# A change to a kernel

A Trainium2 kernel in raw Bass. Each change is traced through the code before it is run; then its result is given, and at the end why.

## The inputs

From the reference program:

~~~python
D_MODEL = 1024
BATCH = 1
SEQ = 256
DEPTH = 1
DEC_BATCH = 1
DEC_SEQ = 1024
PAST_LEN = 128
N_ATTN_HEADS = 8
N_KV_HEADS = 2
ATTN_HEAD_DIM = 64
WINDOW = 128
ATTN_BLOCK = 128
ROPE_THETA = 10000.0
N_GLA_HEADS = 4
GLA_KEY_DIM = 64
GLA_VALUE_DIM = 128
GLA_GATE_RANK = 16
GLA_GATE_NORMALIZER = 16.0
GLA_CHUNK = 64
D_FF = 2816
EPS = 1e-6
ATTN_Q = N_ATTN_HEADS * ATTN_HEAD_DIM
ATTN_KV = N_KV_HEADS * ATTN_HEAD_DIM
GLA_QK = N_GLA_HEADS * GLA_KEY_DIM
GLA_V = N_GLA_HEADS * GLA_VALUE_DIM
MIX_WIDTH = ATTN_Q + GLA_V
IN_SPLIT_OFFSETS = [ATTN_Q, ATTN_Q + ATTN_KV, ATTN_Q + 2 * ATTN_KV, ATTN_Q + 2 * ATTN_KV + GLA_QK, ATTN_Q + 2 * ATTN_KV + 2 * GLA_QK, ATTN_Q + 2 * ATTN_KV + 2 * GLA_QK + GLA_V, ATTN_Q + 2 * ATTN_KV + 2 * GLA_QK + 2 * GLA_V, ATTN_Q + 2 * ATTN_KV + 2 * GLA_QK + 2 * GLA_V + GLA_GATE_RANK]
IN_PROJ_WIDTH = ATTN_Q + 2 * ATTN_KV + 2 * GLA_QK + 2 * GLA_V + 2 * GLA_GATE_RANK
kernel_name = 'hymba_swa_gla_macaron_encoder'
def setup_inputs(seed: int = 0) -> dict:
    key = jax.random.key(seed)
    ks = jax.random.split(key, 24)
    f32 = jnp.float32
    def w(k, shape, fan_in):
        return jax.random.normal(k, shape, f32) * (fan_in ** -0.5)
    def gain(k, shape):
        return 1.0 + 0.01 * jax.random.normal(k, shape, f32)
    return {
        'x_prompt': jax.random.normal(ks[0], (BATCH, SEQ, D_MODEL), f32),
        'x_sample': jax.random.normal(ks[1], (DEC_BATCH, DEC_SEQ, D_MODEL), f32),
        'norm_ffn1': gain(ks[2], (DEPTH, D_MODEL)),
        'w_ffn1_gate': w(ks[3], (DEPTH, D_MODEL, D_FF), D_MODEL),
        'w_ffn1_up': w(ks[4], (DEPTH, D_MODEL, D_FF), D_MODEL),
        'w_ffn1_down': w(ks[5], (DEPTH, D_FF, D_MODEL), D_FF),
        'norm_mix': gain(ks[6], (DEPTH, D_MODEL)),
        'w_in': w(ks[7], (DEPTH, D_MODEL, IN_PROJ_WIDTH), D_MODEL),
        'attn_sink': 0.5 * jax.random.normal(ks[8], (DEPTH, N_ATTN_HEADS), f32),
        'w_gla_decay_fwd': w(ks[9], (DEPTH, GLA_GATE_RANK, GLA_QK), GLA_GATE_RANK),
        'b_gla_decay_fwd': 0.1 * jax.random.normal(ks[10], (DEPTH, GLA_QK), f32),
        'w_gla_decay_bwd': w(ks[11], (DEPTH, GLA_GATE_RANK, GLA_QK), GLA_GATE_RANK),
        'b_gla_decay_bwd': 0.1 * jax.random.normal(ks[12], (DEPTH, GLA_QK), f32),
        'gla_out_norm': gain(ks[13], (DEPTH, GLA_VALUE_DIM)),
        'w_out': w(ks[14], (DEPTH, MIX_WIDTH, D_MODEL), MIX_WIDTH),
        'norm_ffn2': gain(ks[15], (DEPTH, D_MODEL)),
        'w_ffn2_gate': w(ks[16], (DEPTH, D_MODEL, D_FF), D_MODEL),
        'w_ffn2_up': w(ks[17], (DEPTH, D_MODEL, D_FF), D_MODEL),
        'w_ffn2_down': w(ks[18], (DEPTH, D_FF, D_MODEL), D_FF),
        'norm_final': gain(ks[19], (D_MODEL,)),
    }
def setup_inputs(seed=0):
    import zlib
    import numpy as np
    out = dict(_drawn_inputs(seed))
    spreads = {}
    factors = {'norm_ffn1': 8.0,
     'norm_mix': 6.739,
     'attn_sink': 8.0,
     'b_gla_decay_fwd': 4.622,
     'b_gla_decay_bwd': 4.784,
     'gla_out_norm': 8.0,
     'norm_ffn2': 8.0,
     'norm_final': 5.676}
    for name, (base, spread) in spreads.items():
        noise = np.random.default_rng([zlib.crc32(name.encode()), seed]).standard_normal(out[name].shape)
        drawn = base * np.exp(spread * noise) if base else spread * noise
        out[name] = __import__('jax').numpy.asarray(drawn.astype(out[name].dtype))
    for name, factor in factors.items():
        out[name] = (out[name] * factor).astype(out[name].dtype)
    return out
~~~

## The kernel

This version passes the check below. Parts that the changes do not touch are left out, as marked.

~~~python
from contextlib import ExitStack
import concourse.bass as bass
import numpy as np
from concourse import mybir
F32 = mybir.dt.float32
F32R = mybir.dt.float32r
BF16 = mybir.dt.bfloat16
ALU = mybir.AluOpType
ACT = mybir.ActivationFunctionType
AX = mybir.AxisListType
P = 128
D_MODEL = 1024
KT = D_MODEL // P
SEQS = (256, 1024)
TOK = sum(SEQS)
TT = TOK // P
# ... lines 17 to 19 left out
NCH = len(CHUNKS)
EPS = 1e-6
HEADS, KV, HD = 8, 2, 64
HPG = HEADS // KV
GLA_HEADS, DK, DV, RANK = 4, 64, 128, 16
# ... lines 25 to 31 left out
ROW_GV = ROW_GK + GLA_HEADS * DK
ROW_GG = ROW_GV + GLA_HEADS * DV
ROW_R = ROW_GG + GLA_HEADS * DV
IN_W = ROW_R + 2 * RANK
# ... lines 36 to 50 stand in the diff
U_FFN2 = U_OUT + KT
U_END = U_FFN2 + 6 * GROUPS
# ... lines 53 to 58 stand in the diff
def build(nc, x_prompt, x_sample, norm_ffn1, w_ffn1_gate, w_ffn1_up, w_ffn1_down, norm_mix, w_in, attn_sink,
          w_gla_decay_fwd, b_gla_decay_fwd, w_gla_decay_bwd, b_gla_decay_bwd, gla_out_norm, w_out, norm_ffn2,
          w_ffn2_gate, w_ffn2_up, w_ffn2_down, norm_final, c_ident, c_cos, c_sin, c_window, c_gla_masks, c_reset,
          y_prompt, y_sample, proj, x_mid, o_mid):
    ctx = ExitStack()
    with ctx:
        def sb(name, shape, dt=F32, scope=ctx):
            return scope.enter_context(nc.sbuf_tensor(name, shape, dt))
# ... lines 67 to 78 left out
        sinks = sb("sinks", [P, HEADS])
# ... lines 80 to 89 stand in the diff
            hid_hi = sb("hid_hi", [P, 2, TOK], F32R, s)
# ... lines 91 to 98 left out
        with ExitStack() as s:
# ... lines 100 to 106 left out
            kT = sb("kT", [P, TOK], scope=s)
            vN = sb("vN", [P, TT, P], scope=s)
            q_raw = sb("q_raw", [P, TOK], scope=s)
        with ExitStack() as s:
            k_in = sb("k_in", [P, TOK], scope=s)
            k_out = sb("k_out", [P, TOK], scope=s)
            gla_tmp = sb("gla_tmp", [P, TOK], scope=s)
# ... lines 114 to 119 left out
            stage = [sb(f"stage{j}", [P, 512], scope=s) for j in range(2)]
# ... lines 121 to 126 stand in the diff
        with ExitStack() as s:
            cos = sb("cos", [P, TOK], scope=s)
            sin = sb("sin", [P, TOK], scope=s)
            q_sw = sb("q_sw", [P, TOK], scope=s)
            q_rot = [sb("q_rot0", [P, TOK], scope=s)]
# ... lines 132 to 140 left out
        with ExitStack() as s:
            q_e = [sb(f"q_e{j}", [P, TOK], scope=s) for j in range(2)]
# ... lines 143 to 148 left out
        with ExitStack() as s:
            h_hi = sb("h_hi", [P, KT, TOK], F32R, s)
            h_lo = sb("h_lo", [P, KT, TOK], F32R, s)
        h2_hi[0] = sb("h2_hi0", [P, 4, TOK], F32R)
# ... lines 153 to 159 stand in the diff
            return (x2a, x2b)[t // 5][:, t % 5, :]
# ... lines 161 to 164 left out
        ps = ctx.enter_context(nc.psum_tensor("ps", [P, 8, 512], F32))
# ... lines 166 to 189 left out
        def named(prefix, names):
            return {k: sem(f"{prefix}_{k}") for k in names.split()}
        norm_names = "sum mean root scaled turned hi lo"
        N1, NM, N2 = (named(n, norm_names) for n in ("norm_ffn1", "norm_mix", "norm_ffn2"))
        NF = named("norm_final", "sum mean root scaled")
        A1, A2 = (named(n, "gate up silu prod hid_hi hid_lo down added") for n in ("ffn1", "ffn2"))
        O = named("out", "down added")
# ... lines 197 to 209 stand in the diff
        y_stored = sem("y_stored")
# ... lines 211 to 231 left out
        def row_unit(w, row, rows=P):
# ... lines 233 to 238 left out
        IN_COL = {"ak": ROW_AK, "av": ROW_AV, "gk0": ROW_GK, "gk1": ROW_GK + P, "gq0": ROW_GQ, "gq1": ROW_GQ + P,
# ... lines 240 to 255 left out
        def _(sp):
# ... lines 257 to 266 left out
            def load_in(w):
                name = IN_ORDER[w]
                if name == "r":
                    load_unit(U_IN, col_unit(w_in, ROW_R, 2 * RANK), 2 * RANK)
                elif name[:2] == "aq":
                    j = int(name[2])
                    load_to(U_IN + w, lambda raw: [(raw[:, :, e * HD:(e + 1) * HD],
                                                    col_unit(w_in, (j + PAIRS * e) * HD, HD)) for e in range(2)])
                else:
                    load_unit(U_IN + w, col_unit(w_in, IN_COL[name]))
            def load_out(j):
                if j < PAIRS:
                    load_to(U_OUT + j, lambda raw: [(raw[e * HD:(e + 1) * HD, :, :],
                                                     row_unit(w_out, (j + PAIRS * e) * HD, HD)) for e in range(2)])
                else:
                    load_unit(U_OUT + j, row_unit(w_out, j * P))
# ... lines 283 to 306 left out
            for w in range(3):
                load_in(w)
            for t in range(TT):
                sp.wait_ge(A1["added"], 2 * TT * (GROUPS - 1) + 2 * t + 2)
                sp.dma_start(x_mid[t * P:(t + 1) * P, :], x_tile(0, t)).then_inc(x_spilled, 16)
# ... lines 312 to 317 stand in the diff
            for half, (wd, bd) in enumerate(((w_gla_decay_fwd, b_gla_decay_fwd), (w_gla_decay_bwd, b_gla_decay_bwd))):
                to = slice(half * DK, (half + 1) * DK)
                sp.dma_start(w_dec[2 * RANK:2 * RANK + 1, :, to], bd.rearrange("a (h d) -> a h d", d=DK)
                             ).then_inc(G["w_ld"], 16)
# ... lines 322 to 339 left out
            def load_gk(h):
                if h:
                    sp.wait_ge(G["qe"], h)
                    sp.wait_ge(G["decay"], 2 * h)
                wait_stored(f"gk{h // 2}")
                for half in range(2):
                    sp.dma_start(gla_tmp[half * DK:(half + 1) * DK, :], proj[h * DK + ROW_GK:(h + 1) * DK + ROW_GK, :]
                                 ).then_inc(G["tmp_ld"], 16)
# ... lines 348 to 367 left out
            def load_v(h):
                sp.wait_ge(G["vT"], NCH * h)
                wait_stored(f"gv{h}")
                sp.dma_start(gvT[:, :], proj[h * DV + ROW_GV:(h + 1) * DV + ROW_GV, :]).then_inc(G["v_ld"], 16)
# ... lines 372 to 383 left out
            swap(0, IN["ak"], kT)
            load_in(7)
            swap(1, IN["aq0"], q_rot[0])
            load_in(8)
# ... lines 388 to 399 stand in the diff
            load_k_in(0)
            load_k_out(0)
# ... lines 402 to 416 stand in the diff
                c0, n = CHUNKS[c]
                src = o_mid[:, 2 * p * P:(2 * p + 2) * P, c0:c0 + n].rearrange("s (k p) n -> s p k n", p=P)
                for e, to in enumerate((h2_hi[0], h2_lo[0])):
                    sp.dma_start(to[:, 2 * p:2 * p + 2, c0:c0 + n].bitcast(F32), src[e]).then_inc(at_ld[p][c], 16)
            def load_x_back(t):
                sp.dma_start(x_tile(2, t), x_mid[t * P:(t + 1) * P, :]).then_inc(x_loaded[t], 16)
            def gla_loads(i):
                h, k = gla_place(i)
                if k == 0 and 1 <= h < GLA_HEADS - 1:
                    load_q(h + 1)
                if k == 1 and 0 <= h < GLA_HEADS - 1:
                    load_e(h + 1)
                if k == 2 and h >= 0:
                    load_gate(h)
                if k == 3 and h + 2 < GLA_HEADS:
                    load_v(h + 2)
                if k == 4 and 0 <= h < GLA_HEADS - 2:
                    load_gk(h + 2)
                if k == 5 and h + 2 < GLA_HEADS:
                    load_k_out(h + 2)
                if k == 6 and h >= 1:
# ... lines 438 to 473 stand in the diff
                sp.wait_ge(gn["lo_stored"], 16 * (h + 1))
                for e, to in enumerate((h2_hi[1], h2_lo[1])):
                    sp.dma_start(to[:, h, :].bitcast(F32), o_mid[e][rows, :]).then_inc(go_ld[h], 16)
            sp.wait_ge(G["o"], NCH * GLA_HEADS)
# ... lines 478 to 495 left out
        def _(pool):
# ... lines 497 to 499 left out
            def split_lo(unit):
                raw, slot = unit % RAW, w_slot(unit)
                pool.wait_ge(w_hi_ready, unit + 1)
                nc.gpsimd.tensor_tensor(w_lo[slot][:, :, :], w_raw[raw][:, :, :], w_hi[slot][:, :, :].bitcast(F32),
                                        ALU.subtract).then_inc(w_lo_ready, 1)
# ... lines 505 to 518 left out
            split_lo(2)
            root(0, 8)
            root(0, 9)
            for u in range(3, U_IN + 2):
# ... lines 523 to 566 stand in the diff
                nc.gpsimd.tensor_tensor(go[:, :], go[:, :], gg[:, :], ALU.mult).then_inc(gn["gated"], 1)
            def gla_root(h):
                r = grs[:, h % 2, :]
                pool.wait_ge(gn["mean"], h + 1)
# ... lines 571 to 602 stand in the diff
            for t in range(TT):
# ... lines 604 to 609 left out
        def _(act):
# ... lines 611 to 619 left out
            def turned_hi(n, t, bank):
                N = NORMS[n]
                for half in range(2):
                    act.wait_ge(N["turned"], 2 * t + half + 1)
                    nc.scalar.copy(act_hi(n, half)[:, :, t * P:(t + 1) * P],
# ... lines 625 to 631 stand in the diff
                nc.scalar.activation(silu[s % 2][:, 0:n], ps[:, GU + 2 * (s % 2), 0:n], ACT.Silu).then_inc(A["silu"], 1)
                act.wait_ge(A["prod"], s + 1)
                nc.scalar.activation(hid_hi[:, t, c0:c0 + n], prod[s % 2][:, 0:n], ACT.Copy).then_inc(A["hid_hi"], 1)
# ... lines 635 to 677 left out
            def split_in(w):
                act.wait_ge(in_done, NCH * (w - 2))
                split_hi(U_IN + w)
            to_tile = {"ak": kT, "av": q_raw, "aq0": q_rot[0], "aq1": q_raw, "aq2": q_raw, "aq3": q_raw}
            def move(w, c):
                name = IN_ORDER[w]
                c0, n = CHUNKS[c]
                bank = D_BANK(w, c)
                act.wait_ge(in_done, NCH * w + c + 1)
                if w == 0:
                    nc.scalar.copy(rT[0:2 * RANK, c0:c0 + n], ps[0:2 * RANK, bank, 0:n]).then_inc(in_moved, 1)
                elif name in to_tile:
                    nc.scalar.copy(to_tile[name][:, c0:c0 + n], ps[:, bank, 0:n]).then_inc(in_moved, 1)
                else:
                    m = stage_at(w, c)
                    if m >= 2:
                        act.wait_ge(in_stored[m % 2], 16 * (m // 2))
                    to, of = stage[m % 2][:, 0:n], ps[:, bank, 0:n]
                    if name[:2] == "gg":
                        nc.scalar.activation(to, of, ACT.Silu).then_inc(in_moved, 1)
                    elif name[:2] == "gq":
                        nc.scalar.activation(to, of, ACT.Copy, scale=DK ** -0.5).then_inc(in_moved, 1)
                    else:
                        nc.scalar.copy(to, of).then_inc(in_moved, 1)
                    row = IN_COL[name]
                    act.wait_ge(in_moved, NCH * w + c + 1)
                    act.dma_start(proj[row:row + P, c0:c0 + n], to).then_inc(in_stored[m % 2], 16)
# ... lines 705 to 715 left out
            def gate_out(h):
                z, t, b = gla_z[h % 2], gla_t[h % 2], gla_b[h % 2]
                act.wait_ge(G["scan"], 2 * h + 2)
                nc.scalar.activation(t[:, :], b[:, :], ACT.Exp, scale=1.0 / GATE_NORM).then_inc(G["decays"], 1)
                act.wait_ge(G["diff"], 2 * h + 2)
                nc.scalar.activation(z[:, :], z[:, :], ACT.Exp, scale=1.0 / GATE_NORM).then_inc(G["decays"], 1)
                act.wait_ge(G["decays"], 3 * h + 1)
                nc.scalar.activation(b[:, :], b[:, :], ACT.Exp, scale=-1.0 / GATE_NORM).then_inc(G["decays"], 1)
                act.wait_ge(G["decays"], 3 * (h + 1))
                for e, decay in enumerate((t, b, z)):
                    row = ROW_E + (3 * h + e) * P
                    act.dma_start(proj[row:row + P, :], decay[:, :]).then_inc(e_stored[h], 16)
# ... lines 728 to 745 left out
            move(3, 0)
            move(3, 1)
# ... lines 748 to 761 stand in the diff
                    act.wait_ge(T["turned"], n - 1)
                    if n >= 3:
                        act.wait_ge(T["pv"], n - 2)
                    nc.scalar.copy(probsT[:, 0, 0:hi - lo, :],
                                   ps[:, PT, 0:(hi - lo) * P].rearrange("p (j q) -> p j q", q=P)).then_inc(T["pT_act"], 1)
# ... lines 767 to 783 left out
# ... lines 784 to 798 stand in the diff
                        split_in(w + 2)
                    if j in (1, 3, 4):
                        c = (1, 3, 4).index(j)
# ... lines 802 to 807 left out
            def turned(h, name, done, to):
# ... lines 809 to 849 left out
            def gla_step(i):
# ... lines 851 to 865 left out
                if h >= 0 and k == (5 if h == GLA_HEADS - 1 else 7):
# ... lines 867 to 873 stand in the diff
                if j in (1, 3, 4):
                    move(w, (1, 3, 4).index(j))
# ... lines 876 to 889 stand in the diff
# ... lines 890 to 907 left out
        def _(dve):
# ... lines 909 to 919 left out
            def turned_lo(n, t, bank):
                N = NORMS[n]
                for half in range(2):
                    ts = slice(t * P, (t + 1) * P)
                    dve.wait_ge(N["hi"], 2 * t + half + 1)
                    v.tensor_tensor(act_lo(n, half)[:, :, ts], ps[:, bank + half, :].rearrange("p (k n) -> p k n", k=4),
# ... lines 926 to 932 stand in the diff
                    dve.wait_ge(A["hid_hi"], s - 1)
                v.tensor_tensor(prod[s % 2][:, 0:n], silu[s % 2][:, 0:n], ps[:, GU + 2 * (s % 2) + 1, 0:n], ALU.mult
                                ).then_inc(A["prod"], 1)
                dve.wait_ge(A["hid_hi"], s + 1)
                v.tensor_tensor(hid_lo[:, t, c0:c0 + n], prod[s % 2][:, 0:n], hid_hi[:, t, c0:c0 + n].bitcast(F32),
                                ALU.subtract).then_inc(A["hid_lo"], 1)
            def add(A, n, i, t, by, bank):
# ... lines 940 to 973 left out
            for i in range(1, GROUPS):
                ffn_group(A1, 0, i)
            add_norm(1, A1, 0, GROUPS - 1, 0.5)
            dve.wait_ge(A1["down"], 2 * TT * GROUPS)
# ... lines 978 to 985 stand in the diff
                if h >= 2:
                    dve.wait_ge(e_stored[h - 2], 48)
                dve.wait_ge(G["soft"], SOFT * (h + 1))
# ... lines 989 to 992 left out
                v.tensor_tensor_scan(b[fw, :], reset[fw, :], z[fw, :], 0.0, ALU.mult, ALU.add).then_inc(G["scan"], 1)
                v.tensor_tensor_scan(b[bw, ::-1], reset[bw, ::-1], z[bw, ::-1], 0.0, ALU.mult, ALU.add
                                     ).then_inc(G["scan"], 1)
                dve.wait_ge(G["scan"], 2 * h + 2)
                for rows, edge in ((fw, C - 1), (bw, 0)):
                    bc = b[rows, :].rearrange("p (n c) -> p n c", c=C)
# ... lines 999 to 1022 stand in the diff
            def attend(n):
                if 1 <= n < UNITS + 1:
                    normalise(n - 1)
                if 2 <= n < UNITS + 2:
                    lo, hi = key_blocks((n - 2) % TT)
                    dve.wait_ge(T["turned"], n - 1)
                    if n >= 3:
# ... lines 1030 to 1047 stand in the diff
                        g = NCH * j + b // 4
                        c0, m = CHUNKS[b // 4]
                        dve.wait_ge(T["o_hi"], g + 1)
# ... lines 1051 to 1057 stand in the diff
                c0, n = CHUNKS[c]
                t0, t1 = c0 // P, (c0 + n) // P
                if h >= 2:
                    dve.wait_ge(G["o"], NCH * (h - 1))
                dve.wait_ge(G["scores"], NCH * h + c + 1)
                back = ps[:, 1, 0:n].rearrange("p (t i) -> p t i", i=P)
                for d, out in ((0, a[:, t0:t1, :]), (1, back)):
                    v.tensor_tensor(out, ps[:, d, 0:n].rearrange("p (t i) -> p t i", i=P),
                                    masks[:, d:d + 1, :].to_broadcast([P, t1 - t0, P]), ALU.mult
# ... lines 1067 to 1072 stand in the diff
                dve.wait_ge(G["u"], h + 1)
# ... lines 1074 to 1080 left out
            def carry(h, part):
                before = len(steps) * h
                for m in range(part * PER_SLICE, (part + 1) * PER_SLICE):
                    way, n = steps[m]
                    rows, to = (fw, n + 1) if way == "fw" else (bw, n - 1)
# ... lines 1086 to 1094 left out
            def scaled(h, c):
                c0, n = CHUNKS[c]
                o = go[:, c0:c0 + n]
                dve.wait_ge(gn["spread"], NCH * h + c + 1)
                dve.wait_ge(gn["gated"], h + 1)
                v.scalar_tensor_tensor(out=o, in0=o, scalar=gla_gain[:, 0:1], in1=ps[:, GN, 0:n],
                                       op0=ALU.mult, op1=ALU.mult).then_inc(gn["scaled"], 1)
            def keep_lo(h):
                dve.wait_ge(gn["hi"], h + 1)
                v.tensor_tensor(go[:, :].bitcast(F32R), go[:, :], go_hi[:, :].bitcast(F32), ALU.subtract
                                ).then_inc(gn["lo"], 1)
            def gla_step(i):
# ... lines 1107 to 1127 stand in the diff
                    dve.wait_ge(T["norm"], 2 * UNITS)
                    dve.wait_ge(T["turned"], UNITS)
                    dve.wait_ge(T["pT_act"], UNITS)
                if i == 3:
                    dve.wait_ge(T["lo_stored"], 16 * NCH * PAIRS)
# ... lines 1133 to 1143 stand in the diff
                if i < GSTEPS:
# ... lines 1145 to 1158 left out
        def _(pe):
            mm = nc.tensor.matmul
            def mm3(out, wslot, wk, rhs_hi, rhs_lo, first, last, width=P):
                hi, lo = w_hi[wslot][:, wk, 0:width], w_lo[wslot][:, wk, 0:width]
# ... lines 1163 to 1165 left out
            def turn_x(n, t, bank):
                N = NORMS[n]
                pe.wait_ge(N["scaled"], t + 1)
                for half in range(2):
                    for k in range(4):
                        last = nc.tensor.transpose(ps[:, bank + half, k * P:(k + 1) * P],
                                                   xs[t % 2][:, (4 * half + k) * P:(4 * half + k + 1) * P], ident[:, :])
# ... lines 1173 to 1181 stand in the diff
                    pe.wait_ge(A["prod"], s - 1)
                for half, name in enumerate(("gate", "up")):
# ... lines 1184 to 1190 left out
            def down(A, t, bank, hi, lo, units, before=None):
                for half in range(2):
                    if before:
                        before(half)
                    for f in range(2):
# ... lines 1196 to 1200 left out
                        mm(o, hi(f, t), wl, start=False, stop=False)
                        last = mm(o, lo(f, t), wh, start=False, stop=f == 1)
                    last.then_inc(A["down"], 1)
# ... lines 1204 to 1211 stand in the diff
                down(A, t, DN + 2 * (t % 2), lambda f, t: hid_hi[:, f, t * P:(t + 1) * P],
                     lambda f, t: hid_lo[:, f, t * P:(t + 1) * P], base + 6 * i + 4)
            def ffn_group(A, n, base, i, first=0):
# ... lines 1215 to 1261 left out
            def in_chunk(w, c):
                for j, (at, k0, k1) in enumerate(SUB):
                    if at == c:
                        in_slice(w, j)
# ... lines 1266 to 1292 left out
            pe.wait_ge(in_moved, NCH * (IN["av"] + 1))
            pe.wait_ge(G["log"], NCH * 3)
            for c, (c0, n) in enumerate(CHUNKS):
# ... lines 1296 to 1305 stand in the diff
                if 3 <= n < UNITS + 3:
                    b = (n - 3) % TT
                    lo, hi = key_blocks(b)
# ... lines 1309 to 1318 left out
                if 2 <= n < UNITS + 2:
                    lo, hi = key_blocks((n - 2) % TT)
# ... lines 1321 to 1429 left out
            def gla_step(i):
# ... lines 1431 to 1449 left out
                    spread(h, k - 8)
# ... lines 1451 to 1457 stand in the diff
                gla_step(i)
            def out_half(p, t, half):
                m = 2 * (TT * p + t) + half
                if m < 2:
                    pe.wait_ge(in_moved, NCH * N_IN - half)
                else:
                    pe.wait_ge(O["added"], m - 1)
            def o_hi_of(p):
# ... lines 1466 to 1473 stand in the diff
                    if t * P == c0:
                        pe.wait_ge(at_ld[p][c], 32)
                down(O, t, D, o_hi_of(p), o_lo_of(p), U_OUT + 2 * p, lambda half: out_half(p, t, half))
# ... lines 1477 to 1505 left out
    cos = np.concatenate([np.cos(ang), np.cos(ang)]).astype(np.float32)
    sin = np.concatenate([-np.sin(ang), np.sin(ang)]).astype(np.float32)
    q, k = np.arange(P)[:, None], np.arange(P)[None, :]
    window = np.stack([np.where(k >= q, 0.0, NEG), np.where(k <= q, 0.0, NEG)], 1).astype(np.float32)
    j, i = np.arange(P)[:, None], np.arange(P)[None, :]
    same = j // C == i // C
    masks = np.stack([same & (i >= j), same & (i < j)]).astype(np.float32)
# ... lines 1513 to 1537 left out
~~~

## The check

Each version is built for the chip and then run in the instruction-level simulator with its race detector on. The run must end, and the outputs must be finite and agree with the reference within bounds. A version can fail by a data race, a semaphore race, a deadlock, NaN or inf, wrong values, a read of memory that it has not written, or a refusal by the build. The simulator fills memory that was never written with NaN and refuses most reads of bytes that still belong to an earlier tile. The race detector takes semaphore waits and drains, with what follows from them, as order. Queue order serves between TensorE's matmuls and transposes, except in the row-tile case below; on another engine it does not order a compute instruction's write after an earlier compute instruction's read, whatever the distance. It also counts as data races, when nothing orders them, two engines on one PSUM bank and 32-partition quadrant, reads included; two matmuls from different row tiles of one tiling mode into one bank and quadrant; and two Pool instructions in which different Q7 cores both read or both write the same 16 partitions, the cores being counted from each operand's start partition. A wait on an engine's compute instruction covers its earlier compute instructions. Most reads of SBUF or PSUM bytes last written under another tensor's name are refused, padding included.

## Change 1, to the kernel above

~~~diff
--- before.py
+++ after.py
@@ -36,15 +36,18 @@
 IN_TILES = IN_W // P
 ROW_E = IN_TILES * P
 RAW, SPLIT = 3, 4
-SLICES = ((0, 256), (256, 512), (768, 512))
+FIRST_SLICES = ((0, 256), (256, 512), (768, 512))
+EVEN_SLICES = ((0, 432), (432, 424), (856, 424))
 HALF = D_MODEL // 2
 NEG = -1e30
-IN_ORDER = ("r", "ak", "av", "aq0", "aq1",
-            "gk0", "aq2", "gq0", "aq3", "gv0", "gv1", "gk1", "gq1",
-            "gv2", "gv3", "gg0", "gg1", "gg2", "gg3")
-W_TICK = 5
-W_GLA = 13
+IN_ORDER = ("r", "ak", "av", "aq0", "aq1", "gk0",
+            "gq0", "aq2", "gv0", "aq3", "gv1", "gk1", "gq1", "gv2",
+            "gv3", "gg0", "gg1", "gg2", "gg3")
+W_TICK = 6
+W_GLA = 14
 N_IN = len(IN_ORDER)
+P2_SLICES = 5 * (N_IN - W_GLA)
+P3_SLICES = P2_SLICES + 2 * TT
 SUB = ((0, 0, 4), (0, 4, 8), (1, 0, 4), (1, 4, 8), (2, 0, 8))
 U_IN = 6 * GROUPS
 U_OUT = U_IN + N_IN
@@ -53,6 +56,8 @@
 PAIRS = HEADS // 2
 UNITS = PAIRS * TT
 GSTEPS = 43
+def slices(early):
+    return FIRST_SLICES if early else EVEN_SLICES
 def key_blocks(b):
     lo, hi = (0, SEQS[0] // P) if b < SEQS[0] // P else (SEQS[0] // P, TT)
     return max(lo, b - 1), min(hi, b + 2)
@@ -80,10 +85,9 @@
         neg_sinks = sb("neg_sinks", [P, HEADS])
         dec = sb("dec", [P, 2, TOK // C])
         grs = sb("grs", [P, 2, TT])
-        with ExitStack() as s:
-            wmask = sb("wmask", [P, 2, P], BF16, s)
-            stats = [sb(f"stats{j}", [P, 6, 2], scope=s) for j in range(4)]
-        masks = sb("masks", [P, 2, P])
+        wmask = sb("wmask", [P, 2, P], BF16)
+        masks = sb("masks", [P, 2, P], BF16)
+        stats = [sb(f"stats{j}", [P, 5, 2]) for j in range(4)]
         with ExitStack() as s:
             w_hi.append(sb(f"w_hi{SPLIT - 1}", [P, KT, P], F32R, s))
             w_lo.append(sb(f"w_lo{SPLIT - 1}", [P, KT, P], F32R, s))
@@ -121,6 +125,7 @@
         with ExitStack() as s:
             s.enter_context(nc.sbuf_tensor("under_window", [P, 9, TOK], F32))
             window_f = sb("window_f", [P, 2, P], scope=s)
+            masks_f = sb("masks_f", [P, 2, P], scope=s)
         sb("region_r", [P, 9 * TOK + 2 * 512])
         with ExitStack() as s:
             x1 = sb("x1", [P, TT, D_MODEL], scope=s)
@@ -153,7 +158,7 @@
         x2a = sb("x2a", [P, TT // 2, D_MODEL])
         h2_lo[0] = sb("h2_lo0", [P, 4, TOK], F32R)
         x2b = sb("x2b", [P, TT // 2, D_MODEL])
-        MX, NEGM, DSINK, SUM, ESINK, RDEN = range(6)
+        MX, NEGM, SUM, ESINK, RDEN = range(5)
         def x_tile(n, t):
             if n < 2:
                 return x1[:, t, :]
@@ -197,13 +202,13 @@
         NORMS = (N1, NM, N2, NF)
         in_done, in_moved = sem("in_done"), sem("in_moved")
         in_stored = [sem(f"in_stored{j}") for j in range(2)]
-        G = named("gla", "row w_ld mask_ld gate soft log scan diff decays "
+        G = named("gla", "row w_ld gate soft log scan diff decays "
                          "tmp_ld k_in_ld k_out_ld v_ld qe ks ke decay s_zeroed vT vN kT kN scores masking masked "
                          "u u_fw u_bw state o o_kept")
         e_stored = [sem(f"gla_e_stored{h}") for h in range(GLA_HEADS)]
         q_ld = [sem(f"gla_q_ld{j}") for j in range(2)]
         gn = named("gla_norm", "ld gated square sum mean root spread scaled hi lo hi_stored lo_stored")
-        T = named("attn", "cs_ld sw_ld win_ld window products rot vT vN s max negm dsink p es denom norm turned "
+        T = named("attn", "cs_ld sw_ld win_ld window products rot vT vN s max negm p es denom norm turned "
                           "pT_act pT_dve pv o_hi o_lo hi_stored lo_stored")
         at_ld = [[sem(f"attn_o_ld{p}_{c}") for c in range(NCH)] for p in range(2)]
         go_ld = [sem(f"gla_o_ld{h}") for h in range(GLA_HEADS)]
@@ -312,6 +317,7 @@
             load_in(3)
             sp.wait_ge(NM["turned"], 2 * TT)
             sp.dma_start(window_f[:, :, :], c_window).then_inc(T["win_ld"], 16)
+            sp.dma_start(masks_f[:, :, :], c_gla_masks.rearrange("m p n -> p m n")).then_inc(T["win_ld"], 16)
             sp.wait_ge(x_spilled, 16 * TT)
             sp.wait_ge(NM["scaled"], TT)
             sp.wait_ge(G["row"], 2)
@@ -388,12 +394,13 @@
             swap(2, IN["aq1"], q_raw)
             load_in(9)
             load_in(10)
+            load_in(11)
             swap(3, IN["aq2"], q_raw)
-            load_in(11)
             load_in(12)
+            load_in(13)
             swap(4, IN["aq3"], q_raw)
-            load_in(13)
             load_in(14)
+            load_in(15)
             for h in range(GLA_HEADS):
                 sp.wait_ge(e_stored[h], 48)
             load_gk(0)
@@ -402,15 +409,12 @@
             sp.wait_ge(T["rot"], 5)
             load_q(0)
             load_q(1)
+            load_v(0)
+            load_in(16)
             load_e(0)
-            load_v(0)
-            load_in(15)
-            load_in(16)
-            load_gk(1)
-            sp.wait_ge(T["s"], UNITS)
-            sp.dma_start(masks[:, :, :], c_gla_masks.rearrange("m p n -> p m n")).then_inc(G["mask_ld"], 16)
             load_in(17)
             load_in(18)
+            load_gk(1)
             sp.wait_ge(T["hi_stored"], 16 * NCH * PAIRS)
             sp.wait_ge(T["lo_stored"], 16 * NCH * PAIRS)
             def load_at(p, c):
@@ -438,36 +442,39 @@
                     spill_o(h - 1)
                 if k == 6 and h + 2 < GLA_HEADS:
                     load_k_in(h + 2)
-            for i in range(5 * (N_IN - W_GLA) - 3):
+            for i in range(P2_SLICES - 3):
                 gla_loads(i)
-                if i in (4, 9, 14, 19, 24):
-                    load_out((4, 9, 14, 19, 24).index(i))
+                if i % 5 == 4:
+                    load_out(i // 5)
             last = NCH * (N_IN - 1)
             sp.wait_ge(in_done, last + 1)
             load_at(0, 0)
-            gla_loads(27)
+            gla_loads(P2_SLICES - 3)
             sp.wait_ge(in_done, last + 2)
             load_x_back(0)
             load_at(0, 1)
-            gla_loads(28)
+            gla_loads(P2_SLICES - 2)
             sp.wait_ge(in_done, last + 3)
             load_x_back(1)
             load_x_back(2)
             load_at(0, 2)
-            gla_loads(29)
+            gla_loads(P2_SLICES - 1)
+            load_out(4)
             for t in range(3, 6):
                 load_x_back(t)
             load_at(1, 0)
-            gla_loads(30)
-            load_out(5)
-            gla_loads(31)
+            gla_loads(P2_SLICES)
+            gla_loads(P2_SLICES + 1)
             for t in range(6, TT):
                 load_x_back(t)
             load_at(1, 1)
             load_at(1, 2)
-            for i in range(32, 39):
+            for i in range(P2_SLICES + 2, 34):
                 gla_loads(i)
+            load_out(5)
             load_out(6)
+            for i in range(34, 39):
+                gla_loads(i)
             def load_go(h):
                 rows = slice((4 + h) * P, (5 + h) * P)
                 sp.wait_ge(gn["hi_stored"], 16 * (h + 1))
@@ -523,44 +530,8 @@
                 split_lo(u)
             for t in range(TT):
                 root(1, t)
-            def rotate(i, to, src):
-                pool.wait_ge(T["sw_ld"], 64 * (i + 1))
-                nc.gpsimd.tensor_tensor(to[:, :], src[:, :], cos[:, :], ALU.mult).then_inc(T["products"], 1)
-                nc.gpsimd.tensor_tensor(q_sw[:, :], q_sw[:, :], sin[:, :], ALU.mult).then_inc(T["products"], 1)
-                pool.wait_ge(T["products"], 2 * (i + 1))
-                nc.gpsimd.tensor_tensor(to[:, :], to[:, :], q_sw[:, :], ALU.add).then_inc(T["rot"], 1)
-            split_lo(U_IN + 2)
-            split_lo(U_IN + 3)
-            split_lo(U_IN + 4)
-            pool.wait_ge(T["cs_ld"], 64)
-            rotate(0, kT, kT)
-            split_lo(U_IN + 5)
-            split_lo(U_IN + 6)
-            rotate(1, q_rot[0], q_rot[0])
-            split_lo(U_IN + 7)
-            for h in (1, 3):
-                pool.wait_ge(e_stored[h], 48)
-            rotate(2, q_rot[1], q_raw)
-            split_lo(U_IN + 8)
-            split_lo(U_IN + 9)
-            pool.wait_ge(T["s"], TT)
-            rotate(3, q_rot[0], q_raw)
-            split_lo(U_IN + 10)
-            split_lo(U_IN + 11)
-            pool.wait_ge(T["s"], 2 * TT)
-            rotate(4, q_rot[1], q_raw)
-            split_lo(U_IN + 12)
-            def keys_in(h):
-                pool.wait_ge(G["tmp_ld"], 48 * h + 32)
-                pool.wait_ge(G["k_in_ld"], 16 * (h + 1))
-                nc.gpsimd.tensor_tensor(k_in[:, :], gla_tmp[:, :], k_in[:, :], ALU.mult).then_inc(G["ke"], 1)
-            def keys_out(h):
-                pool.wait_ge(G["k_out_ld"], 16 * (h + 1))
-                nc.gpsimd.tensor_tensor(k_out[:, :], gla_tmp[:, :], k_out[:, :], ALU.mult).then_inc(G["ks"], 1)
-            def query(h):
-                pool.wait_ge(G["tmp_ld"], 48 * (h + 1))
-                pool.wait_ge(q_ld[h % 2], 32 * (h // 2 + 1))
-                nc.gpsimd.tensor_tensor(q_e[h % 2][:, :], q_e[h % 2][:, :], gla_tmp[:, :], ALU.mult).then_inc(G["qe"], 1)
+            for w in range(2, W_GLA):
+                split_lo(U_IN + w)
             def gate(h):
                 pool.wait_ge(gn["ld"], 16 * (h + 1))
                 pool.wait_ge(gn["square"], h + 1)
@@ -571,32 +542,24 @@
                 nc.gpsimd.tensor_scalar(r, r, EPS, 1.0, ALU.add, ALU.mult).then_inc(gn["root"], 1)
                 pool.wait_ge(gn["root"], 2 * h + 1)
                 nc.gpsimd.tensor_tensor(r, r, expo[:, :], ALU.pow).then_inc(gn["root"], 1)
-            keys_in(0)
-            keys_out(0)
-            split_lo(U_IN + 13)
-            query(0)
-            split_lo(U_IN + 14)
+            for w in range(W_GLA, W_GLA + 2):
+                split_lo(U_IN + w)
             def gla_step(i):
                 h, k = gla_place(i)
-                if k == 0 and 0 <= h < GLA_HEADS - 1:
-                    keys_in(h + 1)
                 if k == 0 and h >= 1:
                     gate(h - 1)
-                if k == 1 and 0 <= h < GLA_HEADS - 1:
-                    keys_out(h + 1)
                 if k == 2 and h >= 1:
                     gla_root(h - 1)
-                if k == 2 and 0 <= h < GLA_HEADS - 1:
-                    query(h + 1)
                 if k == 7 and h == GLA_HEADS - 1:
                     gate(h)
                     gla_root(h)
             for i in range(GSTEPS):
-                if i < 30 and i % 5 == 0:
+                if i < P2_SLICES and i % 5 == 0:
                     split_lo(U_IN + W_GLA + 2 + i // 5)
-                if i in (30, 40):
-                    split_lo(U_OUT + (i - 30) // 5 + 2)
-                    split_lo(U_OUT + (i - 30) // 5 + 3)
+                if i in (P2_SLICES, P2_SLICES + TT):
+                    split_lo(U_OUT + (i - P2_SLICES) // 5 + 2)
+                if i in (31, P2_SLICES + TT):
+                    split_lo(U_OUT + (3 if i == 31 else 5))
                 gla_step(i)
             for u in range(U_OUT + 6, U_FFN2 + 2):
                 split_lo(u)
@@ -625,7 +588,7 @@
                                    ps[:, bank + half, :].rearrange("p (k n) -> p k n", k=4)).then_inc(N["hi"], 1)
             def hidden(A, i, t, c):
                 s = 6 * i + 3 * t + c
-                c0, n = SLICES[c]
+                c0, n = slices(A is A1 and i == 0)[c]
                 act.wait_ge(A["gate"], s + 1)
                 if s >= 2:
                     act.wait_ge(A["prod"], s - 1)
@@ -748,14 +711,18 @@
             move(3, 2)
             split_in(6)
             gate_in(3)
+            gate_out(2)
             act.wait_ge(T["vT"], 3)
             move(4, 0)
-            gate_out(2)
             move(4, 1)
             move(4, 2)
             split_in(7)
             gate_out(3)
-            act.wait_ge(T["window"], 1)
+            move(5, 0)
+            move(5, 1)
+            move(5, 2)
+            split_in(8)
+            act.wait_ge(T["window"], 2)
             def attend(n):
                 if 2 <= n < UNITS + 2:
                     lo, hi = key_blocks((n - 2) % TT)
@@ -784,15 +751,17 @@
                 if n < UNITS:
                     lo, hi = key_blocks(n % TT)
                     st = stats[n % 4]
-                    act.wait_ge(T["negm"], n + 1)
+                    act.wait_ge(T["negm"], 2 * n + 2)
                     if n >= 2:
                         act.wait_ge(T["turned"], n - 1)
                     for e in range(2):
                         nc.scalar.activation(probs[n % 2][:, e, 0:(hi - lo) * P], ps[:, e, 0:(hi - lo) * P], ACT.Exp,
                                              bias=st[:, NEGM, e:e + 1], scale=HD ** -0.5,
                                              accum_out=st[:, SUM, e:e + 1]).then_inc(T["p"], 1)
-                    act.wait_ge(T["dsink"], n + 1)
-                    nc.scalar.activation(st[:, ESINK, :], st[:, DSINK, :], ACT.Exp).then_inc(T["es"], 1)
+                    j = n // TT
+                    for e in range(2):
+                        nc.scalar.activation(st[:, ESINK, e:e + 1], st[:, NEGM, e:e + 1], ACT.Exp,
+                                             bias=sinks[:, j + PAIRS * e:j + PAIRS * e + 1]).then_inc(T["es"], 1)
             for w in range(W_TICK, W_GLA):
                 for j in range(5):
                     if j == 0 and w > W_TICK:
@@ -867,7 +836,7 @@
                     keep_o(h)
                 if k == 10:
                     keep_hi(h)
-            for i in range(30):
+            for i in range(P2_SLICES):
                 w, j = W_GLA + i // 5, i % 5
                 if j == 0:
                     split_in(w + 2)
@@ -876,14 +845,15 @@
                 if i < 5:
                     attend(UNITS + i)
                 gla_step(i)
-            for i in range(30, 50):
-                if i == 30:
+            for i in range(P2_SLICES, P3_SLICES):
+                if i == P2_SLICES:
                     act.wait_ge(in_done, NCH * N_IN)
                     split_hi(U_OUT + 2)
+                if i == 31:
                     act.wait_ge(G["scores"], NCH * GLA_HEADS)
                     act.wait_ge(G["kT"], NCH * GLA_HEADS)
                     split_hi(U_OUT + 3)
-                if i == 40:
+                if i == P2_SLICES + TT:
                     act.wait_ge(O["down"], 2 * TT)
                     split_hi(U_OUT + 4)
                     split_hi(U_OUT + 5)
@@ -926,7 +896,7 @@
                                     act_hi(n, half)[:, :, ts].bitcast(F32), ALU.subtract).then_inc(N["lo"], 1)
             def hidden(A, i, t, c):
                 s = 6 * i + 3 * t + c
-                c0, n = SLICES[c]
+                c0, n = slices(A is A1 and i == 0)[c]
                 dve.wait_ge(A["silu"], s + 1)
                 dve.wait_ge(A["up"], s + 1)
                 if s >= 2:
@@ -978,8 +948,9 @@
             v.memset(rT[2 * RANK:2 * RANK + 1, :], 1.0).then_inc(G["row"], 1)
             dve.wait_ge(x_spilled, 16 * TT)
             v.memset(w_dec[:, :, :], 0.0).then_inc(G["row"], 1)
-            dve.wait_ge(T["win_ld"], 16)
+            dve.wait_ge(T["win_ld"], 32)
             v.tensor_copy(wmask[:, :, :], window_f[:, :, :]).then_inc(T["window"], 1)
+            v.tensor_copy(masks[:, :, :], masks_f[:, :, :]).then_inc(T["window"], 1)
             dve.wait_ge(G["w_ld"], 80)
             def cumulate(h):
                 z, t, b = gla_z[h % 2], gla_t[h % 2], gla_b[h % 2]
@@ -999,24 +970,45 @@
                     v.tensor_tensor(z[rows, :].rearrange("p (n c) -> p n c", c=C),
                                     bc[:, :, edge:edge + 1].to_broadcast([DK, TOK // C, C]), bc,
                                     ALU.subtract).then_inc(G["diff"], 1)
+            def rotate(i, part, to, src):
+                if part == 0:
+                    dve.wait_ge(T["cs_ld"], 64)
+                    dve.wait_ge(T["sw_ld"], 64 * (i + 1))
+                    if i == 2:
+                        dve.wait_ge(e_stored[1], 48)
+                        dve.wait_ge(e_stored[3], 48)
+                    if i >= 3:
+                        dve.wait_ge(T["s"], TT * (i - 2))
+                    v.tensor_tensor(to[:, :], src[:, :], cos[:, :], ALU.mult).then_inc(T["products"], 1)
+                elif part == 1:
+                    v.tensor_tensor(q_sw[:, :], q_sw[:, :], sin[:, :], ALU.mult).then_inc(T["products"], 1)
+                else:
+                    dve.wait_ge(T["products"], 2 * (i + 1))
+                    v.tensor_tensor(to[:, :], to[:, :], q_sw[:, :], ALU.add).then_inc(T["rot"], 1)
             cumulate(0)
             cumulate(1)
+            for part in range(3):
+                rotate(0, part, kT, kT)
             cumulate(2)
             for c, (c0, n) in enumerate(CHUNKS):
                 dve.wait_ge(T["vT"], c + 1)
                 v.tensor_copy(vN[:, c0 // P:(c0 + n) // P, :],
                               ps[:, c, 0:n].rearrange("p (t d) -> p t d", d=P)).then_inc(T["vN"], 1)
+            for part in range(3):
+                rotate(1, part, q_rot[0], q_rot[0])
             cumulate(3)
             dve.wait_ge(const_set, NEG_SINKS)
             def normalise(n):
                 lo, hi = key_blocks(n % TT)
                 st = stats[n % 4]
-                dve.wait_ge(T["es"], n + 1)
+                dve.wait_ge(T["es"], 2 * n + 2)
                 dve.wait_ge(T["p"], 2 * n + 2)
-                v.tensor_tensor(st[:, RDEN, :], st[:, SUM, :], st[:, ESINK, :], ALU.add).then_inc(T["denom"], 1)
-                dve.wait_ge(T["denom"], 2 * n + 1)
+                for e in range(2):
+                    v.tensor_scalar(st[:, RDEN, e:e + 1], st[:, SUM, e:e + 1], st[:, ESINK, e:e + 1], None, ALU.add
+                                    ).then_inc(T["denom"], 1)
+                dve.wait_ge(T["denom"], 3 * n + 2)
                 v.reciprocal(st[:, RDEN, :], st[:, RDEN, :]).then_inc(T["denom"], 1)
-                dve.wait_ge(T["denom"], 2 * n + 2)
+                dve.wait_ge(T["denom"], 3 * n + 3)
                 for e in range(2):
                     p = probs[n % 2][:, e, 0:(hi - lo) * P]
                     v.tensor_scalar(p, p, st[:, RDEN, e:e + 1], None, ALU.mult).then_inc(T["norm"], 1)
@@ -1030,18 +1022,6 @@
                         dve.wait_ge(T["pv"], n - 2)
                     v.tensor_copy(probsT[:, 1, 0:hi - lo, :],
                                   ps[:, PT + 1, 0:(hi - lo) * P].rearrange("p (j q) -> p j q", q=P)).then_inc(T["pT_dve"], 1)
-                if n < UNITS:
-                    j, b = divmod(n, TT)
-                    lo, hi = key_blocks(b)
-                    st = stats[n % 4]
-                    sink, neg_sink = sinks[:, j:j + PAIRS + 1:PAIRS], neg_sinks[:, j:j + PAIRS + 1:PAIRS]
-                    dve.wait_ge(T["s"], n + 1)
-                    v.reduce_max(st[:, MX, :], ps[:, 0:2, 0:(hi - lo) * P], AX.X).then_inc(T["max"], 1)
-                    dve.wait_ge(T["max"], n + 1)
-                    v.scalar_tensor_tensor(out=st[:, NEGM, :], in0=st[:, MX, :], scalar=-HD ** -0.5, in1=neg_sink,
-                                           op0=ALU.mult, op1=ALU.min).then_inc(T["negm"], 1)
-                    dve.wait_ge(T["negm"], n + 1)
-                    v.tensor_tensor(st[:, DSINK, :], st[:, NEGM, :], sink, ALU.add).then_inc(T["dsink"], 1)
                 if n >= 3:
                     j, b = divmod(n - 3, TT)
                     if (b % 4 == 3 or b == TT - 1) and j < PAIRS:
@@ -1051,7 +1031,24 @@
                         dve.wait_ge(T["lo_stored"], 16 * g)
                         v.tensor_tensor(at_lo[:, 0:m], ps[:, PV, 0:m], at_hi[:, 0:m].bitcast(F32), ALU.subtract
                                         ).then_inc(T["o_lo"], 1)
-            for n in range(UNITS):
+                if n < UNITS:
+                    j, b = divmod(n, TT)
+                    lo, hi = key_blocks(b)
+                    st = stats[n % 4]
+                    dve.wait_ge(T["s"], n + 1)
+                    v.reduce_max(st[:, MX, :], ps[:, 0:2, 0:(hi - lo) * P], AX.X).then_inc(T["max"], 1)
+                    dve.wait_ge(T["max"], n + 1)
+                    for e in range(2):
+                        v.tensor_scalar(st[:, NEGM, e:e + 1], st[:, MX, e:e + 1], -HD ** -0.5,
+                                        neg_sinks[:, j + PAIRS * e:j + PAIRS * e + 1], ALU.mult, ALU.min
+                                        ).then_inc(T["negm"], 1)
+                if n in (1, 2, 3):
+                    rotate(2, n - 1, q_rot[1], q_raw)
+                if n in (12, 13, 14):
+                    rotate(3, n - 12, q_rot[0], q_raw)
+                if n in (22, 23, 24):
+                    rotate(4, n - 22, q_rot[1], q_raw)
+            for n in range(UNITS - 8):
                 attend(n)
             def mask(h, c):
                 a = gla_a[h % 2]
@@ -1067,6 +1064,17 @@
                                     ).then_inc(G["masking"], 1)
                 dve.wait_ge(G["masking"], 2 * (NCH * h + c + 1))
                 v.tensor_tensor(a[:, t0:t1, :], a[:, t0:t1, :], back, ALU.add).then_inc(G["masked"], 1)
+            def keys_in(h):
+                dve.wait_ge(G["tmp_ld"], 48 * h + 32)
+                dve.wait_ge(G["k_in_ld"], 16 * (h + 1))
+                v.tensor_tensor(k_in[:, :], gla_tmp[:, :], k_in[:, :], ALU.mult).then_inc(G["ke"], 1)
+            def keys_out(h):
+                dve.wait_ge(G["k_out_ld"], 16 * (h + 1))
+                v.tensor_tensor(k_out[:, :], gla_tmp[:, :], k_out[:, :], ALU.mult).then_inc(G["ks"], 1)
+            def query(h):
+                dve.wait_ge(G["tmp_ld"], 48 * (h + 1))
+                dve.wait_ge(q_ld[h % 2], 32 * (h // 2 + 1))
+                v.tensor_tensor(q_e[h % 2][:, :], q_e[h % 2][:, :], gla_tmp[:, :], ALU.mult).then_inc(G["qe"], 1)
             def updates_bw(h):
                 if h:
                     dve.wait_ge(G["o"], NCH * h)
@@ -1107,21 +1115,35 @@
                 h, k = gla_place(i)
                 if k == 0 and h >= 0:
                     updates_bw(h)
+                if k == 0 and 0 <= h < GLA_HEADS - 1:
+                    keys_in(h + 1)
+                if k == 1 and 0 <= h < GLA_HEADS - 1:
+                    keys_out(h + 1)
+                if k == (2 if h < 0 else 4) and h + 1 < GLA_HEADS:
+                    mask(h + 1, 0)
+                if 2 <= k <= 4 and h >= 1:
+                    scaled(h - 1, k - 2)
                 if 1 <= k <= 4 and h >= 0:
                     carry(h, k - 1)
-                if 2 <= k <= 4 and h >= 1:
-                    scaled(h - 1, k - 2)
+                if k == 2 and 0 <= h < GLA_HEADS - 1:
+                    query(h + 1)
                 if k >= 8:
                     scaled(h, k - 8)
-                if k == (2 if h < 0 else 4) and h + 1 < GLA_HEADS:
-                    mask(h + 1, 0)
                 if k in (5, 6) and h + 1 < GLA_HEADS:
                     mask(h + 1, k - 4)
                 if k == 5 and h >= 1:
                     keep_lo(h - 1)
                 if k == 10:
                     keep_lo(h)
-            for i in range(30):
+            for n in range(UNITS - 8, UNITS):
+                attend(n)
+                if n == UNITS - 7:
+                    keys_in(0)
+                if n == UNITS - 6:
+                    keys_out(0)
+                if n == UNITS - 3:
+                    query(0)
+            for i in range(P2_SLICES):
                 if i < 5:
                     attend(UNITS + i)
                 if i == 1:
@@ -1133,11 +1155,9 @@
                     for a, b in zip(first_chunks, last_chunks):
                         v.memset(gla_s[fw, a, :], 0.0).then_inc(G["s_zeroed"], 1)
                         v.memset(gla_s[bw, b, :], 0.0).then_inc(G["s_zeroed"], 1)
-                if i == 2:
-                    dve.wait_ge(G["mask_ld"], 16)
                 gla_step(i)
-            for i in range(30, 50):
-                p, t = divmod(i - 30, TT)
+            for i in range(P2_SLICES, P3_SLICES):
+                p, t = divmod(i - P2_SLICES, TT)
                 if p == 0:
                     dve.wait_ge(x_loaded[t], 32)
                 add(O, 2, p, t, 1.0, D)
@@ -1173,9 +1193,9 @@
                     last.then_inc(N["turned"], 1)
             def gate_up(A, n, base, i, t, c, between=None):
                 s = 6 * i + 3 * t + c
-                c0, m = SLICES[c]
+                c0, m = slices(A is A1 and i == 0)[c]
                 if s < NCH:
-                    pe.wait_ge(NORMS[n]["lo"], 2 * (c0 + m) // P)
+                    pe.wait_ge(NORMS[n]["lo"], 2 * ((c0 + m + P - 1) // P))
                 if c == 0:
                     pe.wait_ge(w_lo_ready, LO + base + 6 * i + 2 * t + 2)
                 if s >= 2:
@@ -1204,8 +1224,8 @@
             def ffn_down(A, base, i, t):
                 if t == 0:
                     pe.wait_ge(w_lo_ready, LO + base + 6 * i + 6)
-                for c, (c0, m) in enumerate(SLICES):
-                    if t * P == c0:
+                for c, (c0, m) in enumerate(slices(A is A1 and i == 0)):
+                    if t * P <= c0 < (t + 1) * P:
                         pe.wait_ge(A["hid_lo"], 6 * i + NCH + c + 1)
                 if i or t >= 2:
                     pe.wait_ge(A["added"], 2 * TT * i + 2 * t - 2)
@@ -1296,10 +1316,11 @@
                 for t in range(c0 // P, (c0 + n) // P):
                     last = nc.tensor.transpose(ps[:, c, t * P - c0:(t + 1) * P - c0], q_raw[:, t * P:(t + 1) * P], ident[:, :])
                 last.then_inc(T["vT"], 1)
-            for c in range(NCH):
-                in_chunk(4, c)
+            for w in (4, 5):
+                for c in range(NCH):
+                    in_chunk(w, c)
             pe.wait_ge(const_set, IDENT_BF)
-            pe.wait_ge(T["window"], 1)
+            pe.wait_ge(T["window"], 2)
             pe.wait_ge(T["vN"], 3)
             pe.wait_ge(G["log"], NCH * GLA_HEADS)
             def attend(n):
@@ -1451,7 +1472,7 @@
                 if h >= 0 and k == (5 if h == GLA_HEADS - 1 else 7):
                     outputs(h)
             pe.wait_ge(const_set, ONES)
-            for i in range(30):
+            for i in range(P2_SLICES):
                 in_slice(W_GLA + i // 5, i % 5)
                 if i < 3:
                     attend(UNITS + i)
@@ -1466,8 +1487,8 @@
                 return lambda f, t: h2_hi[p // 2][:, 2 * (p % 2) + f, t * P:(t + 1) * P]
             def o_lo_of(p):
                 return lambda f, t: h2_lo[p // 2][:, 2 * (p % 2) + f, t * P:(t + 1) * P]
-            for i in range(30, 50):
-                p, t = divmod(i - 30, TT)
+            for i in range(P2_SLICES, P3_SLICES):
+                p, t = divmod(i - P2_SLICES, TT)
                 if t == 0:
                     pe.wait_ge(w_lo_ready, LO + U_OUT + 2 * p + 2)
                 for c, (c0, n) in enumerate(CHUNKS):
~~~

### Trace

1. The diff, in order.
- Constants: FFN slices become 432/424/424 except in FFN1 group 0. `IN_ORDER` is permuted, `W_TICK`=6, `W_GLA`=14, `P2_SLICES`=25, `P3_SLICES`=45.
- SBUF: `wmask`, bf16 `masks` and 5-field `stats` become permanent. `masks_f` is placed after `window_f`.
- Semaphores: `mask_ld` and `dsink` go. `negm` and `es` count 2 per unit, `denom` 3, `window` 2, `win_ld` 32.
- SP: loads are reordered and the wait on `T["s"]`, UNITS goes.
- Pool: loses `rotate`, `keys_in`, `keys_out` and `query`. Its out-splits move.
- ACT: `move(5,*)` and `split_in(8)` precede attention. The sink exponent takes `sinks` as bias.
- DVE: gains those four functions and reorders `attend` and `gla_step`.
- PE: ceiling wait, range test in `ffn_down`, unit 5 before attention.

2. Slices. 432+424+424=1280, each under 512 fp32, so one bank. The norm wait gives 2*ceil(432/128)=8, 14 and 20, which covers tiles 0-3, 0-6 and 0-9. In `ffn_down`, c0=432 matches t=3 (384..511) and c0=856 matches t=6 (768..895). These are the first tiles that touch those slices. FIRST gives t=0, 2, 6, as before.

3. Is `hid_hi` overwritten while `down` of the previous group reads it? Slice 0 now spans tiles 0-3 instead of 0-1. ACT writes after `prod` s+1, behind `up` on PE, which covers every earlier PE matmul. Whether `down` for tiles 2 and 3 is earlier depends on `ffn_group`, whose body is left out. It stays an unseen risk.

4. Space. By tensor sizes alone, formerly max(512+192, 1024)=1024 bytes; now 512+512+160=1184. By those sizes growth is 160 bytes, and the total cannot be formed.

5. `masks_f`. It starts 9*1280*4+1024=47104 bytes into region_r and ends at 48128, inside the first 2 KiB stage if the left-out tiles fill 9 TOK. `move(5,0)` now writes stage 0 before `act.wait_ge(T["window"], 2)`. Is that a race with the DVE copy? `gate_out(3)` just before it waits `G["scan"]` 8, and DVE issues those scans after both copies. Closed. The copies wait `win_ld` 32, the full sum of two DMAs. The DMA follows `NM["turned"]` 20, as `window_f` does.

6. Mask dtype: values 0 and 1 are exact in bf16. The PSUM output stays fp32, and each product has one PSUM input.

7. Softmax counts. n=0: `negm` 2, `es` 2, `denom` 2 then 3. n=39: `negm` 80, `es` 80, `denom` 119 then 120. All match the waits. NEGM=min(-mx/8, -sink) and ESINK=exp(NEGM+sink), the old value. ACT reads `sinks` behind `negm`, which DVE produces after `const_set` NEG_SINKS. Reuse of `stats` at n+4 is behind `es` 2n+8 and `negm`.

8. DVE `attend` now waits `o_hi` before the maximum of unit n. Cycle? PE `attend` opens with pv of n-3 and ACT's `if n < UNITS` block is last, so `o_hi` needs no `negm` of n. No cycle.

9. Rotations. `rotate(0)` waits `sw_ld` 64 from `swap(0)`, which needs unit 1 moved; ACT's `gate_out(2)` comes later. `rotate(1)` needs `aq0` moved, and `move(3,*)` precedes `gate_out(2)`. `gate_out(3)` needs cumulate(3), after rotate(1), whose load chain asks only for `load_in(7)` and raw slot 4. `rotate(2)` at n=1..3 waits `e_stored` 1 and 3. `aq2` (w=7) moves at ticks 5-9, after it. `rotate(3)` at 12..14 waits s>=10 and q_raw holds aq2. `aq3` (w=9) moves at 15-19. `rotate(4)` at 22..24 waits s>=20. Pairs 2 and 3 begin at 20 and 30, so each is ready.

10. Raw slots against swaps. `load_in(11)` precedes `swap(3)` and needs split 8, done by ACT before its tick loop. `load_in(13)` precedes `swap(4)` and needs split 10, at tick 10. `load_in(15)` needs split 12, at tick 20. None waits for a later rotation. The tick loop has 8*5=40=UNITS trips.

11. Unit 5 on PE before the wait on `vN`: could its bank be one of 0-2, which DVE is still copying? `D_BANK` is left out. The wait `in_moved, NCH*N_IN - half` fits two banks D and D+1 alternating on 3w+c (56 is D, 55 is D+1), not banks 0-2. `stage_at` is left out too.

12. Keys. DVE `keys_in(0)` at n=33 needs `load_gk(0)` and `load_k_in(0)`, behind load 15. `query(0)` at n=37 needs load_q, load_v and load 16 (split 13, tick 25), then `load_e(0)`, plausibly behind keys at 33 and 34. Acyclic on the printed lines. `load_gk(1)` waits `qe` 1, and keys precede query on DVE, so `gla_tmp` is free. The producer of `decay` is left out.

13. The removed wait on `T["s"]` stood before the load of the old masks tile, which lay over `wmask` and `stats`. That alias is gone, and the later GLA loads still sit behind `hi_stored` and `lo_stored`.

14. Output phase. Steps of 8 per head with h=3 at 32..42 fit GSTEPS=43. Head 3 masks run at 28-30, so ACT's `scores` 12 wait at i=31 can be met. Pool splits out-units 2 at 25, 3 at 31, and 4 then 5 at 35; ACT does the same. PE at i=35 needs `U_OUT`+4 units: ready. `load_out(4)` needs split 1 (i=20), `load_out(5)` split 2 (25), `load_out(6)` split 3 (31); none waits for 35.

15. SP tail. Unit 18 runs at i=20..24; in_done last+1, +2, +3 come at 21, 23, 24. `gla_loads(22)` supplies k_in(3) for DVE i=24, and `gla_loads(24)` supplies q(3) for i=26. x tile 0 is 4096 bytes, columns 0..1023 of a 5120-byte row, so last+2 suffices if the left-out CHUNKS is 512, 512, 256, as SUB suggests.

16. DVE `gla_step` puts mask and `scaled` before `carry`. Their PE producers are left out; nothing printed makes them wait for that `carry`.

17. Forecast: no printed fault. The riskiest new access is `move(5,0)` on stage 0 over `masks_f`, closed by `G["scan"]` 8 in `gate_out(3)`. The residual danger is the wider `hid_hi` slice against the hidden order of `down`, a race if anything; a hang in the moved waits comes next.

Verdict before the run: it passes the check (chance of passing: 70 in 100).

### Result

The version passed the check. It also gave the right result on a Trainium2 chip.

## Why change 1 passed

A near version deadlocked:

~~~text
DeadlockException: Deadlock detected!
simulate(): machine quiescent with 56 timeline(s) still parked — deadlock:
  core 0 I-12004: parked on SemWait { wait: SyncWait { sync_type: semaphore, id: 165, ant_name: Some("in_moved"), wait_mode: sem_ge_imm, wait_value: Some(17), wait_reg: None }, receive_overhead_ns: 29 }
  core 0 I-190
~~~

From that version to this one:

~~~diff
--- before.py
+++ after.py
@@ -1317,6 +1317,7 @@
                     last = nc.tensor.transpose(ps[:, c, t * P - c0:(t + 1) * P - c0], q_raw[:, t * P:(t + 1) * P], ident[:, :])
                 last.then_inc(T["vT"], 1)
-            for c in range(NCH):
-                in_chunk(4, c)
+            for w in (4, 5):
+                for c in range(NCH):
+                    in_chunk(w, c)
             pe.wait_ge(const_set, IDENT_BF)
             pe.wait_ge(T["window"], 2)
~~~

The change makes `W_TICK` 6, so units 0 to 5 must be done before the attention loop. ACT runs `move(5, 0)` to `move(5, 2)` before `act.wait_ge(T["window"], 2)`, and each waits `in_done` of `NCH * w + c + 1`: 16, 17 and 18. PE must therefore produce unit 5 first, and `for w in (4, 5):` around `in_chunk(w, c)` does so.

The near version issued only `in_chunk(4, c)`. PE left unit 4 with `in_done` at 15, and ACT could not pass 16. The reported wait is `in_moved` at least 17. Under a two-bank alternation, inferred from `pe.wait_ge(in_moved, NCH*N_IN - half)`, that is the release for chunk index 18, unit 6 chunk 0. So PE, likely, went on to unit 6 while ACT waited for unit 5. The message does not name the engine, and PE's slice body is left out. The rule comes from the code: both engines share one running count and must take the units in the same order.

A second risk is early staging. `move(5, 0)` writes stage 0, which overlays `window_f` and `masks_f` if the left-out tiles fill 9 TOK. `gate_out(3)` before it waits `G["scan"]` 8. DVE issues those scans after both copies, and by the stated check a wait on an engine's compute instruction covers its earlier compute instructions.

The trace in hindsight. Step 5 closed the staging race soundly on its placement assumption. Step 11 met unit 5 on PE but asked only about its bank, never whether ACT's `in_done` 16 to 18 is produced, so the pairing the near version broke went unchecked.

Step 9: "raw slot 4" is false. `RAW` is 3, so slots run 0 to 2; `load_in(7)` reuses the slot of unit `U_IN + 4`, which is slot 1.

Steps 3, 11, 12, 15 and 16 rested on left-out lines or guesses (`ffn_group`, `D_BANK`, the `decay` producer, `CHUNKS`, PE's GLA steps). The pass settles the `hid_hi` doubt and the moved waits for the checker; the separate chip run gave the right result.

To carry over. When a prologue of units is lengthened on a consumer that waits on a shared running count, check that the producer issues the same units before its own loop starts, and compare both with the new loop's first unit.
